# A change to a kernel

A Trainium2 kernel in raw Bass. Each change is traced through the code before it is run; then its result is given, and at the end why.

## The inputs

From the reference program:

~~~python
D_MODEL = 1024
BATCH = 1
SEQ = 512
DEPTH = 1
MLA_HEADS = 8
MLA_NOPE = 64
MLA_ROPE = 32
MLA_V = 64
MLA_Q_LORA = 512
MLA_KV_LORA = 256
DIL_HEADS = 8
DIL_HEAD_DIM = 64
DIL_PATTERNS = ((128, 1), (512, 4), (2048, 16))
DIL_WIDTH = DIL_HEADS * DIL_HEAD_DIM
MIX_WIDTH = MLA_HEADS * MLA_V + DIL_WIDTH
IN_COLS = MLA_Q_LORA + MLA_KV_LORA + MLA_ROPE + 3 * DIL_WIDTH
SPLITS = (MLA_Q_LORA,
          MLA_Q_LORA + MLA_KV_LORA,
          MLA_Q_LORA + MLA_KV_LORA + MLA_ROPE,
          MLA_Q_LORA + MLA_KV_LORA + MLA_ROPE + DIL_WIDTH,
          MLA_Q_LORA + MLA_KV_LORA + MLA_ROPE + 2 * DIL_WIDTH)
D_FF = 2816
CONV_WIDTH = 3
ROPE_THETA = 10000.0
EPS = 1e-6
Q_BLOCK = 128
NEG_INF = -1e30
DEPTH_2 = 2
MIX_WIDTH_2 = D_MODEL
DA_WIDTH = MIX_WIDTH_2 // 2
SC_WIDTH = MIX_WIDTH_2 // 4
LRU_WIDTH = MIX_WIDTH_2 - DA_WIDTH - SC_WIDTH
DA_HEAD_DIM = 64
DA_HEADS = DA_WIDTH // (2 * DA_HEAD_DIM)
NUM_BUCKETS = 32
MAX_DISTANCE = 128
SUBLN_EPS = 1e-5
SC_KERNEL = 3
def setup_inputs(seed=0):
    out = dict(first_inputs(seed))
    for name, value in second_inputs(seed + 1).items():
        if name != "x":
            out[name + "_2"] = value
    return out
def setup_inputs(seed=0):
    import zlib
    import numpy as np
    out = dict(_drawn_inputs(seed))
    spreads = {}
    factors = {'g_mix_norm': 5.883,
     'g_q_lat': 8.0,
     'g_kv_lat': 3.434,
     'g_mla_q_nope': 8.0,
     'g_mla_q_pe': 8.0,
     'g_mla_k_nope': 8.0,
     'g_mla_k_pe': 8.0,
     'g_dil_q': 8.0,
     'g_dil_k': 8.0,
     'b_conv': 4.054,
     'ffn1_norm_2': 4.244,
     'lam_k1_2': 5.199,
     'lam_k2_2': 8.0,
     'subln_gain_2': 20.081,
     'lru_conv_b_2': 113.392,
     'lru_ba_2': 200.0,
     'lru_bx_2': 200.0,
     'ffn2_norm_2': 6.284,
     'final_norm_2': 20.871,
     'lru_wa_2': 28.008,
     'lru_lambda_2': 25.312,
     'lru_conv_w_2': 8.0,
     'lru_wx_2': 8.0}
    for name, (base, spread) in spreads.items():
        noise = np.random.default_rng([zlib.crc32(name.encode()), seed]).standard_normal(out[name].shape)
        drawn = base * np.exp(spread * noise) if base else spread * noise
        out[name] = __import__('jax').numpy.asarray(drawn.astype(out[name].dtype))
    for name, factor in factors.items():
        out[name] = (out[name] * factor).astype(out[name].dtype)
    return out
~~~

## The kernel

This version passes the check below. Parts that the changes do not touch are left out, as marked.

~~~python
from contextlib import ExitStack
import math
import numpy as np
import concourse.bass as bass
from concourse import mybir
from concourse.alu_op_type import AluOpType as ALU
ACT = mybir.ActivationFunctionType
F32 = mybir.dt.float32
F32R = mybir.dt.float32r
I32 = mybir.dt.int32
P = 128
S = 512
# ... lines 13 to 15 left out
FT = FF // P
# ... lines 17 to 54 left out
STREAM = stream_order()
# ... lines 56 to 62 left out
        if f[0] == "2":
            out += [("in2" + f[1], n) for n in range(11)] + [("pad", f)] + [("w_out" + f[1], n) for n in range(4)]
        out += ffn_units(f)
    return out + [("pad", 0), ("pad", 1)]
STORED = {name: v for v, name in enumerate(stored_order())}
U_ALL = len(STORED)
def column_plan():
    at, n = {}, 0
    for name, w in (("c", 8), ("b_ada", 48), ("g_mix", 8), ("g_q_lat", 4), ("g_kv_lat", 2), ("g_q", 1),
                    ("g_k", 1), ("g_dq", 1), ("g_dk", 1), ("g_ffn", 8), ("w_conv0", 44), ("w_conv1", 44),
                    ("w_conv2", 44), ("b_conv", 44), ("final", 8), ("ffn1_0", 8), ("freq_dil", 1), ("freq_mla", 1)):
        at[name] = n
        n += w
    return at, n
def layer_plan():
    at, n = {}, 0
    for name, w in (("ffn1", 8), ("mix", 8), ("ffn2", 8), ("next", 8), ("subln", 1), ("sc_w", 6), ("lru_w", 8),
                    ("lru_b", 2), ("lambda", 2), ("ba", 2), ("bx", 2), ("lam", 4), ("lam_init", 1),
                    ("sub_scale", 1)):
        at[name] = n
        n += w
    return at, n
COL, NCOL = column_plan()
LCOL, NLCOL = layer_plan()
CONST = {name: n * P for n, name in enumerate(("ident", "ones", "perm64", "permq"))}
# ... lines 88 to 93 stand in the diff
C2 = float(np.round((TWO_PI - C1) * 2 ** 22) / 2 ** 22)
C3 = TWO_PI - C1 - C2
MAGIC = 1.5 * 2 ** 23
LOG_EXP = "natural_log_exp_and_others"
SUB_EPS = 1e-5
class Signals:
    def __init__(self, nc, ctx):
        self.nc, self.ctx = nc, ctx
        self.sems, self.count, self.value, self.built = {}, {}, {}, False
    def inc(self, kind, *step, by=1):
        if kind not in self.sems:
            self.sems[kind] = self.ctx.enter_context(self.nc.semaphore("s_" + kind))
        self.count[kind] = self.count.get(kind, 0) + by
        if self.built:
            assert self.value[step] == (kind, self.count[kind]), (kind, step)
        else:
            assert step not in self.value, step
            self.value[step] = (kind, self.count[kind])
        return self.sems[kind], by
    def land(self, kind, *step):
        return self.inc(kind, *step, by=16)
    def at(self, *step):
        if not self.built:
            return None, 0
        kind, v = self.value[step]
        return self.sems[kind], v
# ... lines 120 to 124 left out
def build(nc, wstream, ada_in, x_in, pos_in, cols_in, layer_in, const_in, strip_in, bucket_in, rel_in, lru_in, y_out):
    scratch = nc.dram_tensor("bias_by_distance", (8, 640), F32, kind="Internal").ap()
    strips_dram = nc.dram_tensor("bias_strips", (8, P, S), F32, kind="Internal").ap()
    with ExitStack() as ctx:
        sig = Signals(nc, ctx)
        inc, land, at = sig.inc, sig.land, sig.at
        top = [-(-nc.sbuf_base // 64) * 64]
        def place(name, shape, dt=F32, where=None):
            if where is None:
                where = top[0]
                top[0] += -(-int(np.prod(shape[1:])) * 4 // 32) * 32
                assert top[0] <= nc.sbuf_usable_end, name
# ... lines 137 to 143 left out
        big = top[0]
# ... lines 145 to 163 left out
        stat = [place(f"stat{s}", [P, 16]) for s in range(4)]
        ps = ctx.enter_context(nc.psum_tensor("ps", [P, 8, S], F32))
# ... lines 166 to 180 left out
        E = [region(f"E{s}", 33 + 2.5 * s, [P, PACKED]) for s in range(2)]
# ... lines 182 to 206 left out
        z2 = region("z2", 0, [P, FT, S])
        EE = [[region(f"EE{h}{m}", 22 + 5 * h + 2.5 * m, [P, PACKED]) for m in range(2)] for h in range(2)]
        PT2 = region("PTT", 32, [P, PACKED])
        vtok2 = region("vtok2", 34.5, [P, 4, P])
        strip2 = [[region(f"strip{h}{m}", 35.5 + 2 * h + m, [P, S]) for m in range(2)] for h in range(2)]
# ... lines 212 to 219 left out
        def bank(b, m=P, n=S, lo=0):
# ... lines 221 to 235 left out
        def tiny(h, n):
            at_ = 28 * (h % 2) + 4 * n
            return sel[:, at_:at_ + 4]
# ... lines 239 to 263 left out
        def pe_program(pe):
# ... lines 265 to 344 left out
            def kv_weights(kt, e, at_, m):
                return tuple(by_heads(w[N_KVB % 2])[:, kt, e, at_:at_ + m] for w in (whi, wlo))
# ... lines 347 to 376 left out
            def statistics(t):
# ... lines 378 to 394 left out
                ins.then_inc(*inc("stat", "stat", t))
            def turn(t):
                tile, rows, by, _, _ = source(t)
# ... lines 398 to 406 left out
            def scale(t, b, *free):
                for step in free:
                    pe.wait_ge(*at(*step))
# ... lines 410 to 426 left out
            def head_scores(h, *free):
                for step in free:
                    pe.wait_ge(*at(*step))
# ... lines 430 to 437 left out
                if h > 0:
                    pe.wait_ge(*at("top", h - 1))
                for i in Q_ORDER:
                    b, off, _ = QAT[i]
                    ins = pe.matmul(ps[:, b, off:off + P * (i + 1)], q[lo:lo + d, P * i:P * (i + 1)],
                                    key[lo:lo + d, 0:P * (i + 1)], start=True, stop=True)
                ins.then_inc(*inc("scores", "scores", h))
# ... lines 445 to 452 left out
            def head_turn(h, banks):
                pe.wait_ge(*at("exp", h))
                for b in banks:
# ... lines 456 to 461 left out
                    for j in range(4):
                        if KAT[j][0] == b:
                            for i in range(j, 4):
                                src, to = QAT[i][2] + P * j, KAT[j][1] + P * (i - j)
                                ins = pe.transpose(ps[:, (3, 4, 3)[b], to:to + P], E[h % 2][:, src:src + P], C("ident"))
                    ins.then_inc(*inc("turn", "turn", h, b))
            def head_mix(h, *free):
                e = h % 2
                for step in free:
                    pe.wait_ge(*at(*step))
# ... lines 472 to 487 left out
            def z_half(j, half, b, *free):
# ... lines 489 to 491 left out
                for step in free:
                    pe.wait_ge(*at(*step))
# ... lines 494 to 565 left out
            head_scores(8, ("top", 7))
# ... lines 567 to 577 left out
            def wo_rest(c, kts, *free):
                u = N_WO + 2 + c // 4
                pe.wait_ge(*at("lo", u))
                for step in free:
                    pe.wait_ge(*at(*step))
# ... lines 583 to 586 left out
            for h in range(8, HEADS):
# ... lines 588 to 599 left out
                if h == HEADS - 1:
                    wo_rest(0, (0, 1, 2), ("top", h), ("out_lo", 6))
# ... lines 602 to 656 left out
                        ins.then_inc(*inc("unit", "unit", u))
            feed_forward("c", "conv", [("x_wo", 0), ("x_wo", 1), ("x_wo", 2), ("x_wo", 4)], False)
            def layer(l):
                before = "x_c" if l == 0 else "x_20"
                feed_forward(f"1{l}", f"1{l}", [(before, 4 + n) for n in range(4)], True)
                in2 = [UNIT[f"in2{l}", n] for n in IN2_ORDER]
                for c in range(2):
                    for m in range(2):
                        pe.wait_ge(*at(f"x_1{l}", 4 + 2 * c + m))
                    unit(in2[c], (2 * c, 2 * c + 1), (lambda kt: ("a", f"in2{l}", kt)) if c == 0 else None, a_parts)
                    if c == 0:
                        pe.wait_ge(*at("added", f"in2{l}", DT - 1))
                        total(6, f"in2{l}")
                def quarter(n):
                    c, m, half = 2 + n // 4, n // 2 % 2, n % 2
                    u = in2[c]
                    if n % 4 == 0:
                        pe.wait_ge(*at("lo", u))
                    if n == 0:
                        pe.wait_ge(*at("rstd", f"in2{l}"))
                    if n % 2 == 0 and n >= 4:
                        pe.wait_ge(*at("z2", l, 2 * IN2_ORDER[c - 1] + m))
                    for kt in range(4 * half, 4 * half + 4):
                        ins = mm3(bank(6 + m), u % 2, kt * 2 + m, P, ahi[:, kt, :], alo[:, kt, :], kt == 0, kt == DT - 1)
                    if n % 4 == 3:
# ... lines 682 to 701 stand in the diff
                        pe.wait_ge(*at(*step))
                    for j in range(4):
                        ins = pe.transpose(ps[:, 4, P * j:P * (j + 1)], z2[:, 8 + h, P * j:P * (j + 1)], C("ident"))
                    ins.then_inc(*inc("values", "values2", l, h))
                def turn(h, banks, *free):
                    for step in free:
                        pe.wait_ge(*at(*step))
                    for b in banks:
                        pe.wait_ge(*(at("turned2", l, h, 0) if b == 2 else at("prob2", l, h)))
                        for j in range(4):
                            if KAT[j][0] == b:
                                for i in range(j, 4):
                                    src, to = QAT[i][2] + P * j, KAT[j][1] + P * (i - j)
                                    ins = pe.transpose(ps[:, (3, 4, 3)[b], to:to + P], EE[h % 2][0][:, src:src + P], C("ident"))
                        ins.then_inc(*inc("turn", "turn2", l, h, b))
                def mix(h):
                    pe.wait_ge(*at("vtok2", l, h))
                    if h > 0:
                        pe.wait_ge(*at("mixed_lo", l, h - 1))
                    for i in range(4):
                        if i < 3:
                            pe.wait_ge(*at("turned2", l, h, i))
                        for j in range(i + 1):
                            src = KAT[j][2] + P * (i - j)
                            ins = pe.matmul(ps[:, 5, P * i:P * (i + 1)], PT2[:, src:src + P], vtok2[:, j, :], start=(j == 0), stop=(j == i))
# ... lines 727 to 732 left out
                def lru_gates(f, *free):
                    pe.wait_ge(*at("lru_x", l, f))
                    pe.wait_ge(*at("bd", LAYERS - 1))
                    for step in free:
                        pe.wait_ge(*at(*step))
                    pe.matmul(bank(3), bd[l][:, f, :], W[0][:], start=True, stop=True).then_inc(*inc("gate_mm", "gate_mm", l, f, 0))
                    pe.matmul(bank(4), bd[l][:, 2 + f, :], W[0][:], start=True, stop=True).then_inc(*inc("gate_mm", "gate_mm", l, f, 1))
                def out_part(c):
                    u = UNIT[f"wout{l}", c // 4]
                    pe.wait_ge(*at("lo", u))
                    if c < 2:
                        pe.wait_ge(*at("z2", l, 20 + c))
# ... lines 745 to 765 left out
                scores(0, 0)
                quarter(1)
                quarter(2)
                scores(0, 1)
# ... lines 770 to 775 left out
                scores(1, 0)
# ... lines 777 to 781 left out
                scores(1, 1)
# ... lines 783 to 790 left out
                scores(2, 0)
# ... lines 792 to 796 left out
                scores(2, 1)
# ... lines 798 to 805 left out
                scores(3, 0)
# ... lines 807 to 810 left out
                scores(3, 1)
# ... lines 812 to 840 left out
        def act_program(act):
# ... lines 842 to 848 left out
            def root(b, key):
                if key == "x":
                    act.wait_ge(*at("total", key))
                    act.activation(rstd[:], bank(b), ACT.Sqrt, bias=EPS, scale=1.0 / D).then_inc(*inc("total_read", "total_read", key))
# ... lines 853 to 857 left out
                act.activation(rstd[:], rstd[:], ACT.Exp, scale=-0.5).then_inc(*inc("total_read", "total_read", key))
# ... lines 859 to 871 left out
            def modulated(key, g, sh):
                for j in range(DT):
                    act.wait_ge(*at("scaled", key, j))
                    act.activation(ahi[:, j, :], tmp[j % 4][:], ACT.Identity, bias=mod[:, sh + j:sh + j + 1])\
# ... lines 876 to 907 left out
            for l in range(LAYERS):
# ... lines 909 to 912 left out
                act.activation(a[:, 8:10], a[:, 8:10], ACT.Exp, scale=-1.0).then_inc(*inc("decay_act", "decay_e", l))
            act.wait_ge(*at("lam_sum"))
            for l in range(LAYERS):
                ins = act.activation(lsmall[l][:, 2:4], ps[:, 6, 2 * l:2 * l + 2], ACT.Exp)
# ... lines 917 to 935 left out
            for n, (cos, sin) in enumerate(((cos_dq, sin_dil), (cos_q, sin_mla))):
# ... lines 937 to 940 left out
                act.activation(cos[:], tmp[n][:], ACT.Sin, bias=HALF_PI, scale=-1.0).then_inc(*inc("table", "table", n))
# ... lines 942 to 955 left out
            def squares(t, rows, b):
                n = NORMED.index(t)
                if n >= 2:
                    act.wait_ge(*at("stat", NORMED[n - 2]))
# ... lines 960 to 962 left out
            def projected(t):
# ... lines 964 to 967 left out
                else:
                    tile, rows, _, _, _ = source(t)
# ... lines 970 to 979 left out
            def head_seed(kind, b, n, out, bias):
                act.wait_ge(*at("stat", {"q": ("qp", 1), "kv": ("kn", 3), "z": ("z", 7)}[kind]))
                act.activation(out[0:n, :], ps[0:n, b, :], ACT.Ln, bias=bias).then_inc(*inc("head_seed", "head_log", kind))
                act.wait_ge(*at("head_log", kind))
                act.activation(out[0:n, :], out[0:n, :], ACT.Exp, scale=-0.5).then_inc(*inc("head_seed", "head_seed", kind))
# ... lines 985 to 1006 left out
            def head_exp(h):
                act.wait_ge(*at("top", h))
                st, e = stat[h % 2], E[h % 2]
                for i in Q_ORDER:
                    w = slice(QAT[i][2], QAT[i][2] + P * (i + 1))
                    ins = act.activation(e[:, w], e[:, w], ACT.Exp, bias=st[:, 4 + i:5 + i], accum_out=st[:, 8 + i:9 + i])
                ins.then_inc(*inc("exp", "exp", h))
# ... lines 1014 to 1018 left out
            def head_turned(h):
                if h >= 1:
                    act.wait_ge(*at("mix", h - 1))
                for b, w, to in ((0, 512, 0), (1, 512, 512), (2, 256, 1024)):
                    act.wait_ge(*at("turn", h, b))
                    act.activation(PT[:, to:to + w], ps[:, (3, 4, 3)[b], 0:w], ACT.Copy).then_inc(*inc("turned", "turned", h, b))
# ... lines 1025 to 1071 left out
            def convolved(f, i, m, off):
                j = 2 * i + m + off * FT
                b = 2 * off + m
                if m == 0:
                    act.wait_ge(*at("unit", UNIT[("up" if off else "gate") + f, i]))
                if i > 0:
                    act.wait_ge(*(at("product", f, i - 1, m) if off else at("hidden", f, 2 * i - 2 + m)))
                elif off == 0:
                    act.wait_ge(*at("a", "conv", DT - 2 + m))
                act.activation(tmp[b][:], bank(b), ACT.Identity, bias=col("b_conv", j), scale=col("w_conv2", j))\
                    .then_inc(*inc("conv_1", "conv_1", f, i, off, m))
# ... lines 1083 to 1089 left out
                        for m in range(2):
                            convolved(f, i, m, 0)
                    if i == 0:
                        act.preload_act_table(ACT.Silu)
                    for m in range(2):
                        act.wait_ge(*at("gate_out", f, i, m))
                        act.activation(tmp[m][:], tmp[m][:], ACT.Silu).then_inc(*inc("silu", "silu", f, i, m))
                    split(v + 2)
                    if f == "c":
                        for m in range(2):
                            convolved(f, i, m, 1)
                    for m in range(2):
                        act.wait_ge(*at("product" if f == "c" else "up_out", f, i, m))
                        act.activation(hhi[:, 2 * i + m, :], tmp[m][:], ACT.Copy).then_inc(*inc("h_hi", "h_hi", f, 2 * i + m))
                for c in range(4):
                    for part in range(3):
                        u = UNIT["down" + f, 3 * c + part]
                        if u + 2 < len(UNITS):
                            split(u + 2)
                    residual("x_" + f, gain, sum_key, None, 2 * c)
            feed_forward("c", "10", lambda j: ffn_gain("c", j))
            def layer(l):
                feed_forward(f"1{l}", f"in2{l}", lambda j: ffn_gain(f"1{l}", j), f"1{l}")
                k = UNIT[f"in2{l}", IN2_ORDER[0]]
                split(k + 2)
                root(6, f"in2{l}")
                act.preload_act_table_set(LOG_EXP)
                split(k + 3)
                def exp(h, m):
                    act.wait_ge(*at("top2", l, h, m))
                    st, e = stat[2 * (h % 2) + m], EE[h % 2][m]
                    for i in Q_ORDER:
                        w = slice(QAT[i][2], QAT[i][2] + P * (i + 1))
                        ins = act.activation(e[:, w], e[:, w], ACT.Exp, bias=st[:, 4 + i:5 + i], accum_out=st[:, 8 + i:9 + i])
                    ins.then_inc(*inc("exp", "exp2", l, h, m))
                def values(h):
                    act.wait_ge(*at("values2", l, h))
                    if h > 0:
                        act.wait_ge(*at("mix2", l, h - 1))
                    act.activation(vtok2[:], ps[:, 4, :].rearrange("p (j d) -> p j d", j=4), ACT.Copy).then_inc(*inc("vtok", "vtok2", l, h))
                def turned(h):
                    if h > 0:
                        act.wait_ge(*at("mix2", l, h - 1))
                    for b, w, to in ((0, 512, 0), (1, 512, 512), (2, 256, 1024)):
                        act.wait_ge(*at("turn2", l, h, b))
                        act.activation(PT2[:, to:to + w], ps[:, (3, 4, 3)[b], 0:w], ACT.Copy).then_inc(*inc("turned", "turned2", l, h, b))
                def sub_square(h):
                    act.wait_ge(*at("mix2", l, h))
                    if h > 0:
                        act.wait_ge(*at("sub_sq", l, h - 1))
                    for i in range(4):
                        ins = act.activation(sq[0][:, P * i:P * (i + 1)], ps[:, 5, P * i:P * (i + 1)], ACT.Square, accum_out=tiny(h, SUM)[:, i:i + 1])
                    ins.then_inc(*inc("sub_sq", "sub_sq", l, h))
                def sub_seed(h):
                    act.wait_ge(*at("sub_mean", l, h))
                    act.activation(tiny(h, LOG), tiny(h, MEAN), ACT.Ln, scale=1.0 / P).then_inc(*inc("sub_seed", "sub_log", l, h))
                    act.wait_ge(*at("sub_log", l, h))
                    act.activation(tiny(h, SEED), tiny(h, LOG), ACT.Exp, scale=-0.5).then_inc(*inc("sub_seed", "sub_seed", l, h))
                def head_out(h):
                    act.wait_ge(*at("features", l, h))
                    act.activation(mixed_parts(h)[0], bank(5), ACT.Copy, scale=lsmall[l][:, 6:7]).then_inc(*inc("mixed_hi", "mixed_hi", l, h))
                def split_mixed(n):
                    act.wait_ge(*at("mixed", l, n))
                    act.activation(mixed_parts(n)[0], z2[:, MIXED_AT[n], :], ACT.Copy).then_inc(*inc("mixed_hi", "mixed_hi", l, n))
                def lru_in(f):
                    act.wait_ge(*at("z2", l, 12 + f))
                    if f > 0:
                        act.wait_ge(*at("scan", l, f - 1))
                    act.activation(W[0][:], z2[:, 12 + f, :], ACT.Identity, bias=lcol(l, "lru_b", f), scale=lcol(l, "lru_w", 6 + f))\
                        .then_inc(*inc("lru_1", "lru_1", l, f))
                def lru_gates(f):
# ... lines 1161 to 1163 left out
                    act.activation(W[1][:], bank(3), ACT.Sigmoid, bias=lcol(l, "ba", f))
                    act.wait_ge(*at("gate_mm", l, f, 1))
                    act.activation(W[2][:], bank(4), ACT.Sigmoid, bias=lcol(l, "bx", f)).then_inc(*inc("gate_x", "gate_x", l, f))
# ... lines 1167 to 1169 left out
                    act.activation(W[3][:], W[1][:], ACT.Exp, scale=nsp).then_inc(*inc("tanh", "tanh", l, f))
# ... lines 1171 to 1175 left out
                def conv_in(f):
                    act.wait_ge(*at("conv_p", l, f))
                    act.activation(z2[:, 16 + f, :], z2[:, 18 + f, :], ACT.Copy, scale=lcol(l, "sc_w", 4 + f)).then_inc(*inc("sc_1", "sc_1", l, f))
                def gelu(f):
                    act.wait_ge(*at("z2", l, 20 + f))
                    if f > 0:
                        act.wait_ge(*at("mixed", l, 6))
                    act.activation(tmp[2][:], z2[:, 20 + f, :], ACT.Gelu_apprx_tanh).then_inc(*inc("gelu", "gelu", l, f))
                exp(0, 0)
                exp(0, 1)
# ... lines 1186 to 1188 left out
                exp(1, 0)
# ... lines 1190 to 1192 left out
                exp(1, 1)
# ... lines 1194 to 1198 left out
                exp(2, 0)
# ... lines 1200 to 1202 left out
                exp(2, 1)
# ... lines 1204 to 1209 left out
                exp(3, 0)
                split(k + 9)
                values(2)
                exp(3, 1)
# ... lines 1214 to 1249 left out
        def dve_program(dve):
# ... lines 1251 to 1254 left out
            def root(key):
# ... lines 1256 to 1265 left out
                dve.scalar_tensor_tensor(rstd[:], sq[1][:], 1.5, rstd[:], ALU.add, ALU.mult).then_inc(*inc("rstd", "rstd", key))
            def clear(key):
                dve.memset(rstd[:], D * 1e-6 / P).then_inc(*inc("clear", "clear", key))
            def add_square(key, j):
                dve.wait_ge(*at("x_sq", key, j))
                dve.wait_ge(*(at("added", key, j - 1) if j else at("clear", key)))
                dve.tensor_tensor(rstd[:], rstd[:], sq[j % 2][:], ALU.add).then_inc(*inc("added", "added", key, j))
            def residual(step, name, scale, gain, sum_key, j0):
                dve.wait_ge(*at(*step))
                if sum_key == "end" and j0 == DT - 2:
                    j = DT - 2
                    dve.scalar_tensor_tensor(x[:, j, :], bank(2), scale(j), x[:, j, :], ALU.mult, ALU.add).then_inc(*inc("x", name, j))
                    add_square("end", j)
                    dve.wait_ge(*at("unit", len(UNITS) - 1))
                    dve.scalar_tensor_tensor(x[:, j + 1, :], bank(3), scale(j + 1), x[:, j + 1, :], ALU.mult, ALU.add)\
                        .then_inc(*inc("x", name, j + 1))
                    return
                for m in range(2):
                    dve.scalar_tensor_tensor(x[:, j0 + m, :], bank(2 * (j0 // 2 % 2) + m), scale(j0 + m), x[:, j0 + m, :], ALU.mult, ALU.add)\
# ... lines 1285 to 1293 left out
            def modulated(key, root_key, n_gain, g, sh):
                dve.wait_ge(*at("rstd", root_key))
                dve.wait_ge(*at("gain", n_gain))
                for j in range(DT + 1):
# ... lines 1298 to 1302 left out
                    if j > 0:
                        n = j - 1
                        dve.wait_ge(*at("a_hi", key, n))
                        dve.scalar_tensor_tensor(alo[:, n, :], tmp[n % 4][:], mod[:, sh + n:sh + n + 1], ahi[:, n, :].bitcast(F32),
                                                 ALU.add, ALU.subtract).then_inc(*inc("a", "a", key, n))
            def scaled_gain(n, g, c):
                dve.tensor_scalar(gcol[:, 8 * n:8 * n + 8], mod[:, c:c + 8], 1.0, None, ALU.add).then_inc(*inc("gain", "gain_1", n))
# ... lines 1310 to 1312 left out
            def ada_acc(a):
# ... lines 1314 to 1319 left out
                for kt in range(DT):
# ... lines 1321 to 1325 left out
                    else:
                        dve.wait_ge(*at("ada_part", a, kt - 2))
                        dve.scalar_tensor_tensor(y, w, c, y, ALU.mult, ALU.add).then_inc(*inc("ada_part", "ada_part", a, kt))
            def ada_out(a, b, lo):
                dve.wait_ge(*at("ada_mm", a))
                dve.tensor_tensor(mod[:, 2 * a:2 * a + 2], ps[:, b, lo:lo + 2], cols[:, COL["b_ada"] + 2 * a:COL["b_ada"] + 2 * a + 2], ALU.add)\
# ... lines 1332 to 1347 left out
            for l in range(LAYERS):
                a = lsmall[l]
                dve.wait_ge(*at("decay_e", l))
                dve.tensor_scalar(a[:, 10:12], a[:, 8:10], 1.0, None, ALU.add).then_inc(*inc("decay", "decay_1", l))
# ... lines 1352 to 1356 left out
            dve.tensor_tensor(mod[:, 0:16], ps[:, 7, 0:16], cols[:, COL["b_ada"]:COL["b_ada"] + 16], ALU.add).then_inc(*inc("mod", "mod_early"))
# ... lines 1358 to 1364 left out
            dve.scalar_tensor_tensor(dist[:, 0:512], ps[0:8, 0, :], 8.0, onehot[0:8, 640:1152], ALU.mult, ALU.add)
            dve.scalar_tensor_tensor(dist[:, 512:640], ps[0:8, 1, 0:128], 8.0, onehot[0:8, 1152:1280], ALU.mult, ALU.add)\
# ... lines 1367 to 1371 left out
            def angle(n):
# ... lines 1373 to 1375 left out
                dve.tensor_scalar(m, a, 1.0 / TWO_PI, MAGIC, ALU.mult, ALU.add).then_inc(*inc("angle", "turns_m", n))
                dve.wait_ge(*at("turns_m", n))
                dve.tensor_scalar(m, m, -MAGIC, None, ALU.add).then_inc(*inc("angle", "turns", n))
                dve.wait_ge(*at("turns", n))
                for i, c in enumerate((C1, C2, C3)):
                    dve.scalar_tensor_tensor(a, m, -c, a, ALU.mult, ALU.add).then_inc(*inc("angle", "reduced", n, i))
# ... lines 1382 to 1406 left out
            for l in range(LAYERS):
                a = lsmall[l]
                dve.wait_ge(*at("decay_1", l))
                dve.tensor_scalar(a[:, 14:16], a[:, 10:12], -1.0, None, ALU.add).then_inc(*inc("decay", "decay_d", l))
# ... lines 1411 to 1413 left out
                dve.tensor_tensor(a[:, 14:16], a[:, 14:16], a[:, 16:18], ALU.add).then_inc(*inc("decay", "decay_n", l))
# ... lines 1415 to 1417 left out
                dve.tensor_tensor(a[:, 12:14], a[:, 12:14], a[:, 16:18], ALU.add).then_inc(*inc("decay", "decay_t0", l))
# ... lines 1419 to 1430 left out
                dve.tensor_tensor(a[:, 4:5], a[:, 4:5], lcol(l, "lam_init"), ALU.add).then_inc(*inc("decay", "lam", l))
                dve.wait_ge(*at("lam", l))
                dve.tensor_scalar(a[:, 5:6], a[:, 4:5], -1.0, None, ALU.mult).then_inc(*inc("decay", "lam_neg", l))
            def sine(t):
                _, rows, _, _, sin = source(t)
# ... lines 1436 to 1440 left out
            def head_root(kind, b, n, r, bias):
                y, t = r[0:n, :], newton[0:n, :]
                dve.wait_ge(*at("head_seed", kind))
                dve.wait_ge(*at("stat", {"q": ("qp", 1), "kv": ("kn", 3), "z": ("z", 7)}[kind]))
                for step, a, c, b_, op in (("square", y, -0.5, y, ALU.mult), ("error", ps[0:n, b, :], bias, t, ALU.add)):
                    dve.scalar_tensor_tensor(t, a, c, b_, op, ALU.mult).then_inc(*inc("r", "r_" + step, kind))
                    dve.wait_ge(*at("r_" + step, kind))
                dve.scalar_tensor_tensor(y, t, 1.5, y, ALU.add, ALU.mult).then_inc(*inc("r", "r", kind))
            def head(t, b):
                dve.wait_ge(*at("scale", t))
                tile, rows, _, _, _ = source(t)
                if t[0] in ("qn", "kn"):
# ... lines 1453 to 1455 left out
                    for e in range(2):
                        w = slice(64 * e, 64 * e + 64)
                        ins = dve.scalar_tensor_tensor(out[0:64, 2 * t[1] + e, :], tile[w], gains[w, n:n + 1], ps[w, b, :], ALU.mult, ALU.mult)
                elif t[0] == "qp":
                    dve.wait_ge(*at("roped", t))
                    for i in range(4):
                        w = slice(32 * i, 32 * i + 32)
# ... lines 1463 to 1503 left out
            def head_top(h):
                dve.wait_ge(*at("scores", h))
# ... lines 1506 to 1509 left out
                st = stat[h % 2]
                for i in Q_ORDER:
                    b, off, to = QAT[i]
                    w = P * (i + 1)
                    dve.tensor_tensor_reduce(out=E[h % 2][:, to:to + w], in0=ps[:, b, off:off + w], in1=strip_row[:, S - w:S],
                                             scale=96.0 ** -0.5 if h < 8 else 64.0 ** -0.5, scalar=-3e38, op0=ALU.add, op1=ALU.max,
                                             accum_out=st[:, i:i + 1]).then_inc(*inc("row_max", "row_max", h, i))
                dve.wait_ge(*at("row_max", h, Q_ORDER[-1]))
                dve.tensor_scalar(st[:, 4:8], st[:, 0:4], -1.0, None, ALU.mult).then_inc(*inc("top", "top", h))
            def head_sum(h):
                dve.wait_ge(*at("exp", h))
                if h >= 4:
                    dve.wait_ge(*at("otok", h // 2 - 2))
                dve.reciprocal(row_r(h // 2).rearrange("p (i e) -> p e i", e=2)[:, h % 2, :], stat[h % 2][:, 8:12]).then_inc(*inc("row_r", "row_r", h))
# ... lines 1524 to 1562 left out
            def x_wo(c):
# ... lines 1564 to 1569 left out
                dve.scalar_tensor_tensor(x[:, j, :], bank(6 if c < 8 else WO_BANK[j]), mod[:, 16 + j:17 + j], x[:, j, :], ALU.mult, ALU.add)\
# ... lines 1571 to 1608 left out
            def convolve(f, i, off):
                for d, w in ((1, "w_conv1"), (2, "w_conv0")):
                    for m in range(2):
                        j, b = 2 * i + m + off * FT, 2 * off + m
                        dve.wait_ge(*(at("conv_1", f, i, off, m) if d == 1 else at("conv_2", f, i, off, m)))
                        dve.scalar_tensor_tensor(tmp[b][:, d:], bank(b, n=S - d), col(w, j), tmp[b][:, d:], ALU.mult, ALU.add)\
                            .then_inc(*(inc("conv", "conv_2", f, i, off, m) if d == 1 else
                                        inc("conv", "up_out" if off else "gate_out", f, i, m)))
# ... lines 1617 to 1649 left out
                                .then_inc(*inc("up_out", "up_out", f, i, m))
                    for m in range(2):
                        dve.wait_ge(*at("h_hi", f, 2 * i + m))
                        if f == "c" and i == 0:
                            dve.wait_ge(*at("scratch"))
                        dve.tensor_tensor(hlo[:, 2 * i + m, :], tmp[m][:], hhi[:, 2 * i + m, :].bitcast(F32), ALU.subtract)\
                            .then_inc(*inc("hidden", "hidden", f, 2 * i + m))
                dve.wait_ge(*at("silu_r" if f != "c" else "silu", f, HALF - 1, 1))
                clear(sum_key)
                if f == "c":
                    dve.wait_ge(*at("mod", U_ADA - 1))
                for c in range(4):
                    for part in range(3):
                        u = UNIT["down" + f, 3 * c + part]
                        if u + 2 < len(UNITS):
                            split(u + 2)
                    residual(("unit", u) if u < len(UNITS) - 1 else ("end_mm",), "x_" + f, lambda j: ffn_scale(f, j), None if sum_key == "end" else (lambda j: ffn_gain(f, j)), sum_key, 2 * c)
            feed_forward("c", "10")
            def layer(l):
                feed_forward(f"1{l}", f"in2{l}", f"1{l}")
                k = UNIT[f"in2{l}", IN2_ORDER[0]]
                def z_out(t):
                    n, m = IN2_ORDER.index(t // 2), t % 2
                    if n < 2:
                        dve.wait_ge(*at("unit", k + n))
# ... lines 1675 to 1695 stand in the diff
                    dve.wait_ge(*at("exp2", l, h, 1))
                    dve.wait_ge(*at("lam_neg", l))
                    dve.reciprocal(st1[:, 12:16], st1[:, 8:12]).then_inc(*inc("row_sum_r", "row_sum_r2", l, h))
                    dve.scalar_tensor_tensor(tiny(h, FLOOR), st0[:, 8:12], P * SUB_EPS, st0[:, 8:12], ALU.mult, ALU.mult)\
                        .then_inc(*inc("row_sum_r", "floor", l, h))
                    dve.wait_ge(*at("row_sum_r2", l, h))
                    dve.scalar_tensor_tensor(st0[:, 12:16], st0[:, 8:12], lsmall[l][:, 5:6], st1[:, 12:16], ALU.mult, ALU.mult)\
                        .then_inc(*inc("minus_lam", "minus_lam", l, h))
                    dve.wait_ge(*at("minus_lam", l, h))
                    for i in Q_ORDER:
                        w = slice(QAT[i][2], QAT[i][2] + P * (i + 1))
                        ins = dve.scalar_tensor_tensor(E0[:, w], E1[:, w], st0[:, 12 + i:13 + i], E0[:, w], ALU.mult, ALU.add)
                    ins.then_inc(*inc("prob", "prob2", l, h))
                def sub_mean(h):
                    dve.wait_ge(*at("sub_sq", l, h))
                    dve.wait_ge(*at("floor", l, h))
                    dve.tensor_tensor(tiny(h, MEAN), tiny(h, SUM), tiny(h, FLOOR), ALU.add).then_inc(*inc("sub_mean", "sub_mean", l, h))
                def sub_scale(h):
                    y = tiny(h, SEED)
                    dve.wait_ge(*at("sub_seed", l, h))
                    dve.tensor_tensor(tiny(h, SQUARE), y, y, ALU.mult).then_inc(*inc("sub_mean", "sub_y2", l, h))
                    dve.wait_ge(*at("sub_y2", l, h))
                    dve.scalar_tensor_tensor(tiny(h, SQUARE), tiny(h, MEAN), -0.5 / P, tiny(h, SQUARE), ALU.mult, ALU.mult)\
                        .then_inc(*inc("sub_mean", "sub_my2", l, h))
                    dve.wait_ge(*at("sub_my2", l, h))
                    dve.scalar_tensor_tensor(tiny(h, SCALE), tiny(h, SQUARE), 1.5, y, ALU.add, ALU.mult).then_inc(*inc("sub_mean", "sub_scale", l, h))
# ... lines 1722 to 1731 left out
                def split_mixed(n):
                    hi, lo = mixed_parts(n)
                    dve.wait_ge(*at("mixed_hi", l, n))
                    dve.tensor_tensor(lo, z2[:, MIXED_AT[n], :], hi.bitcast(F32), ALU.subtract).then_inc(*inc("mixed_lo", "mixed_lo", l, n))
                def lru_in(f):
                    dve.wait_ge(*at("lru_1", l, f))
                    for d in range(1, 4):
                        if d > 1:
                            dve.wait_ge(*at("lru_tap", l, f, d - 1))
                        dve.scalar_tensor_tensor(W[0][:, d:], z2[:, 12 + f, 0:S - d], lcol(l, "lru_w", 2 * (3 - d) + f), W[0][:, d:],
                                                 ALU.mult, ALU.add)\
                            .then_inc(*(inc("lru_x", "lru_tap", l, f, d) if d < 3 else inc("lru_x", "lru_x", l, f)))
                def lru_mult(f):
# ... lines 1745 to 1748 left out
                    dve.scalar_tensor_tensor(th, r, 1.0, th, ALU.add, ALU.mult).then_inc(*inc("gate_dve", "mult_0", l, f))
                    dve.wait_ge(*at("mult_0", l, f))
                    dve.tensor_scalar(th, th, -1.0, 2.0 ** -116, ALU.mult, ALU.max).then_inc(*inc("gate_dve", "mult", l, f))
                def lru_scan(f):
# ... lines 1753 to 1756 left out
                    dve.tensor_tensor_scan(z2[:, 12 + f, :], W[3][:], W[2][:], 0.0, ALU.mult, ALU.add).then_inc(*inc("scan", "scan", l, f))
                def conv_out(f):
                    dve.wait_ge(*at("sc_1", l, f))
                    for d in range(1, 3):
                        if d > 1:
                            dve.wait_ge(*at("sc_tap", l, f, d - 1))
                        dve.scalar_tensor_tensor(z2[:, 16 + f, d:], z2[:, 18 + f, 0:S - d], lcol(l, "sc_w", 2 * (2 - d) + f), z2[:, 16 + f, d:],
                                                 ALU.mult, ALU.add)\
                            .then_inc(*inc("sc_tap", "sc_tap", l, f, d))
                    dve.wait_ge(*at("sc_tap", l, f, 2))
                    dve.tensor_tensor(z2[:, 14 + f, :], z2[:, 16 + f, :], z2[:, 14 + f, :], ALU.mult).then_inc(*inc("mixed", "mixed", l, 4 + f))
                def gated(f):
                    dve.wait_ge(*at("gelu", l, f))
                    dve.wait_ge(*at("scan", l, f))
                    dve.tensor_tensor(z2[:, 12 + f, :], tmp[2][:], z2[:, 12 + f, :], ALU.mult).then_inc(*inc("mixed", "mixed", l, 6 + f))
                def x_part(c):
                    u = UNIT[f"wout{l}", c // 4]
                    dve.wait_ge(*(at("unit", u) if c % 4 == 3 else at("out_part", l, c)))
                    dve.tensor_tensor(x[:, c, :], bank(OUT_BANK[c]), x[:, c, :], ALU.add).then_inc(*inc("x_part", "x_part2", l, c))
# ... lines 1776 to 1783 left out
                top(0, 0)
                z_out(8)
                top(0, 1)
# ... lines 1787 to 1790 left out
                top(1, 0)
# ... lines 1792 to 1796 left out
                top(1, 1)
# ... lines 1798 to 1803 left out
                top(2, 0)
# ... lines 1805 to 1809 left out
                top(2, 1)
# ... lines 1811 to 1816 left out
                top(3, 0)
# ... lines 1818 to 1822 left out
                top(3, 1)
# ... lines 1824 to 1869 left out
        def pool_program(pool):
# ... lines 1871 to 1889 left out
            pool.tensor_tensor(own[0:10, 3:4], C("ident")[0:10, 8:9], C("ident")[0:10, 9:10], ALU.add).then_inc(*inc("constants", "own_a"))
            pool.wait_ge(*at("own_a"))
            pool.tensor_scalar(KV_EPS, own[0:10, 3:4], 1e-6 - 1e-12, 1e-12, ALU.mult, ALU.add)
            pool.tensor_scalar(Q_EPS, C("ident")[0:17, 16:17], 1e-6 - 1e-12, 1e-12, ALU.mult, ALU.add).then_inc(*inc("constants", "own"))
# ... lines 1894 to 1898 left out
            def rotate(t):
                tile, rows, _, cos, _ = source(t)
# ... lines 1901 to 1906 left out
                pool.tensor_tensor(tile, tile, tmp[n % 2][0:rows, :], ALU.add).then_inc(*inc("rotated", "roped", t))
# ... lines 1908 to 1915 left out
            for j in range(8):
                rotate(("z", j))
            pool.wait_ge(*at("top", 7))
            pool.dma_start(strip_row[:], strip_in[1]).then_inc(*land("d_dil", "strip", 1))
            def strip(l, h, m):
                pool.wait_ge(*at("strips"))
                pool.dma_start(strip2[h % 2][m][:], strips_dram[2 * h + m]).then_inc(*land(f"d_strip{h % 2}{m}", "strip2", l, h, m))
            def feed_forward(f):
                if f == "c":
                    return
                for i in range(HALF):
                    for m in range(2):
                        pool.wait_ge(*at("silu", f, i, m))
                        pool.tensor_tensor(tmp[m][:], tmp[m][:], rstd[:], ALU.mult).then_inc(*inc("silu_r", "silu_r", f, i, m))
            def layer(l):
                feed_forward(f"1{l}")
                pool.wait_ge(*at(f"x_1{l}", DT - 1))
                for h in range(2):
                    for m in range(2):
                        strip(l, h, m)
                def lru_gx(f):
                    pool.wait_ge(*at("gate_x", l, f))
                    pool.tensor_tensor(W[2][:], W[2][:], W[0][:], ALU.mult).then_inc(*inc("lru_gx", "lru_gx", l, f))
                def conv_p(f):
                    pool.wait_ge(*at("z2", l, 16 + f))
                    pool.wait_ge(*at("z2", l, 18 + f))
                    pool.tensor_tensor(z2[:, 18 + f, :], z2[:, 16 + f, :], z2[:, 18 + f, :], ALU.mult).then_inc(*inc("conv_p", "conv_p", l, f))
                for m in range(2):
                    pool.wait_ge(*at("top2", l, 0, m))
                    strip(l, 2, m)
                for m in range(2):
                    pool.wait_ge(*at("top2", l, 1, m))
                    strip(l, 3, m)
                lru_gx(0)
                lru_gx(1)
                conv_p(0)
                conv_p(1)
                feed_forward(f"2{l}")
            for l in range(LAYERS):
                layer(l)
        def sp_program(sp):
            def load(v):
                name, slot, sem = STREAM[v], raw[v % 2], f"ld{v % 2}"
                if v >= 2:
                    gone = STREAM[v - 2]
                    sp.wait_ge(*(at("ada_part", gone[1], DT - 1) if gone[0] == "ada" else at("lo", UNIT[gone])))
                if name[0] == "wo" or name[0][:4] == "wout":
                    pair, half = name[1] % 2, name[1] // 2 if name[0] == "wo" else 1 - name[1] // 2
                    for n in range(2):
                        sp.dma_start(slot[:, 8 * n:8 * n + 8, :], wstream[STORED["w_o" + name[0][2:], 2 * pair + n]][:, 8 * half:8 * half + 8, :])\
                            .then_inc(*(land(sem, "raw", v) if n else land(sem, "raw_half", v)))
                else:
                    sp.dma_start(slot[:], wstream[STORED[name]]).then_inc(*land(sem, "raw", v))
            for a in range(ADA_EARLY):
                if a == 6:
                    load(0)
                sp.dma_start(early[:, a], ada_in[a]).then_inc(*land(f"d_side{a}", "early", a))
            for v in range(1, len(STREAM)):
                load(v)
            for j, n in ((0, 2), (2, 2), (4, 2), (6, 1), (7, 1)):
# ... lines 1976 to 1981 left out
        for program, _ in programs:
# ... lines 1983 to 1985 left out
        for program, engine in programs:
# ... lines 1987 to 2007 left out
def stream_of(v, ada_at):
# ... lines 2009 to 2018 left out
    def pairs(a, b, off):
        for j in range(HALF):
            order = [(kt, 256 * j + P * m, P) for kt in range(DT) for m in range(2)]
            parts.append(blocks_of(a, order))
            parts.append(blocks_of(b, [(kt, c + off, w) for kt, c, w in order]))
# ... lines 2024 to 2026 left out
    tiles = list(range(12)) + [18, 19] + list(range(12, 18)) + [20, 21]
# ... lines 2028 to 2081 left out
def kernel(**inputs):
# ... lines 2083 to 2098 left out
    for l in range(LAYERS):
# ... lines 2100 to 2102 left out
        lam_init = 0.8 - 0.6 * math.exp(-0.3 * l)
# ... lines 2104 to 2135 left out
~~~

## The check

Each version is built for the chip and then run in the instruction-level simulator with its race detector on. The run must end, and the outputs must be finite and agree with the reference within bounds. A version can fail by a data race, a semaphore race, a deadlock, NaN or inf, wrong values, a read of memory that it has not written, or a refusal by the build. The simulator fills memory that was never written with NaN and refuses most reads of bytes that still belong to an earlier tile.

## Change 1, to the kernel above

~~~diff
--- before.py
+++ after.py
@@ -88,6 +88,9 @@
 QAT = {3: (0, 0, 0), 2: (1, 0, 512), 0: (1, 384, 896), 1: (2, 0, 1024)}
 KAT = {0: (0, 0, 0), 1: (1, 0, 512), 3: (1, 384, 896), 2: (2, 0, 1024)}
 Q_ORDER = (3, 2, 0, 1)
+MAP_AT = {(0, 3): (0, 0), (1, 3): (1, 0), (0, 2): (2, 0), (1, 2): (0, 0),
+          (0, 1): (1, 0), (1, 0): (0, 384), (0, 0): (2, 384), (1, 1): (1, 256)}
+MAP_STEP = (((0, 3), (1, 3)), ((0, 2), (1, 2), (0, 1), (1, 0), (0, 0), (1, 1)))
 PACKED = 1280
 TWO_PI = 2 * math.pi
 C1 = 6.28125
@@ -682,20 +685,18 @@
                         ins.then_inc(*inc("unit", "unit", u))
                     elif half:
                         ins.then_inc(*inc("tile_mm", "z2_mm", l, 2 * IN2_ORDER[c] + m))
-                def scores(h, m):
-                    lo = 64 * m
-                    if m == 0:
+                def scores(h, step):
+                    if step == 0:
                         pe.wait_ge(*at("z2", l, h))
                         pe.wait_ge(*at("z2", l, 4 + h))
-                    if h == 0 and m == 0:
-                        pe.wait_ge(*at("z2", l, 5))
-                    else:
-                        pe.wait_ge(*at("top2", l, *((h, 0) if m else (h - 1, 1))))
-                    for i in Q_ORDER:
-                        b, off, _ = QAT[i]
-                        ins = pe.matmul(ps[:, b, off:off + P * (i + 1)], z2[lo:lo + 64, h, P * i:P * (i + 1)],
-                                        z2[lo:lo + 64, 4 + h, 0:P * (i + 1)], start=True, stop=True)
-                    ins.then_inc(*inc("scores", "scores2", l, h, m))
+                        pe.wait_ge(*(at("top2", l, h - 1, 1) if h else at("z2", l, 5)))
+                    for m, i in MAP_STEP[step]:
+                        if step and i == 2:
+                            pe.wait_ge(*at("row_max2", l, h, 1, 3))
+                        b, off = MAP_AT[m, i]
+                        lo, w = 64 * m, P * (i + 1)
+                        ins = pe.matmul(ps[:, b, off:off + w], z2[lo:lo + 64, h, P * i:w], z2[lo:lo + 64, 4 + h, 0:w], start=True, stop=True)
+                    ins.then_inc(*inc("scores", "scores2", l, h, step))
                 def values(h, *free):
                     pe.wait_ge(*at("z2", l, 8 + h))
                     for step in free:
@@ -1675,21 +1676,24 @@
                     else:
                         dve.wait_ge(*(at("unit", k + n) if m else at("z2_mm", l, t)))
                     dve.tensor_tensor(z2[:, t, :], bank(2 * n + m if n < 2 else 6 + m), rstd[:], ALU.mult).then_inc(*inc("z2", "z2", l, t))
-                def top(h, m):
+                def top(h, step):
                     slot = h % 2
-                    dve.wait_ge(*at("scores2", l, h, m))
-                    dve.wait_ge(*at("strip2", l, h, m))
-                    if h >= 2 and m == 0:
+                    dve.wait_ge(*at("scores2", l, h, step))
+                    if h >= 2 and step == 0:
                         dve.wait_ge(*at("turn2", l, h - 2, 2))
-                    st, e = stat[2 * slot + m], EE[slot][m]
-                    for i in Q_ORDER:
-                        b, off, to = QAT[i]
-                        w = P * (i + 1)
-                        dve.tensor_tensor_reduce(out=e[:, to:to + w], in0=ps[:, b, off:off + w], in1=strip2[slot][m][:, S - w:S],
-                                                 scale=0.125, scalar=-3e38, op0=ALU.add, op1=ALU.max, accum_out=st[:, i:i + 1])\
-                            .then_inc(*inc("row_max", "row_max2", l, h, m, i))
-                    dve.wait_ge(*at("row_max2", l, h, m, Q_ORDER[-1]))
-                    dve.tensor_scalar(st[:, 4:8], st[:, 0:4], -1.0, None, ALU.mult).then_inc(*inc("top", "top2", l, h, m))
+                    for m in range(2):
+                        if step == 0:
+                            dve.wait_ge(*at("strip2", l, h, m))
+                        st, e = stat[2 * slot + m], EE[slot][m]
+                        for i in (3,) if step == 0 else (2, 0, 1):
+                            b, off = MAP_AT[m, i]
+                            w, to = P * (i + 1), QAT[i][2]
+                            dve.tensor_tensor_reduce(out=e[:, to:to + w], in0=ps[:, b, off:off + w], in1=strip2[slot][m][:, S - w:S],
+                                                     scale=0.125, scalar=-3e38, op0=ALU.add, op1=ALU.max, accum_out=st[:, i:i + 1])\
+                                .then_inc(*inc("row_max", "row_max2", l, h, m, i))
+                        if step:
+                            dve.wait_ge(*at("row_max2", l, h, m, 1))
+                            dve.tensor_scalar(st[:, 4:8], st[:, 0:4], -1.0, None, ALU.mult).then_inc(*inc("top", "top2", l, h, m))
                 def prob(h):
                     st0, st1 = stat[2 * (h % 2)], stat[2 * (h % 2) + 1]
                     E0, E1 = EE[h % 2]
~~~

### Trace

1. The diff, hunk by hunk.
- Constants: `MAP_AT` gives each (map m, query block i) a bank and column. `MAP_STEP` puts (0,3),(1,3) in step 0 and the other six in step 1.
- PE `scores(h, step)`: PSUM banks 0 to 2, reads of z2 tiles h and 4+h, waits on `z2`, `top2` and now `row_max2`, increment `scores2`.
- DVE `top(h, step)`: reads banks 0 to 2 and both strips, writes `EE[slot][m]` and `stat[2*slot+m]`, increments `row_max2`. `top2` for both maps is now raised only in step 1.

2. PSUM columns. Step 0 uses bank 0 [0,512) and bank 1 [0,512). Step 1 uses bank 2 [0,384) and [384,512), bank 0 [0,384) and [384,512), bank 1 [0,256) and [256,512). Each bank ends at 512 fp32, which is 2 KiB, and no two blocks of a step overlap. Every matmul is `start=True, stop=True`. When (1,0) clears the bits of bank 0 after (1,2), the Trainium skill (PSUM page) says that only bits are cleared, so the data of (1,2) stays.

3. Does step 1 overwrite scores before they are read? The first two pairs, (0,2) and (1,2), both meet `pe.wait_ge(*at("row_max2", l, h, 1, 3))`. DVE raises `row_max` for (0,3), then for (1,3), so the second count covers the reads of banks 0 and 1. Bank 2 of head h-1 was read before `top2(h-1, 1)`, which step 0 awaits. At h=0 the wait `z2(l, 5)` is kept. For head 1 the same holds with `top2(0, 1)`, and for head 3 with `top2(2, 1)`. DVE reads step 1 only after `scores2(h, 1)`, which the last matmul raises. No TensorE write meets a DVE read in one bank.

4. Row tiles: map 0 sits on partitions 0 to 63 and map 1 on 64 to 127. Can two row tiles write one bank at once? In step 1, bank 0 gets only map 1 and bank 2 only map 0. Bank 1 gets (0,1) and, two instructions later, (1,1). Between them (0,0) uses the same rows as (0,1), so it streams after it. The Trainium skill (TensorE page) has matmuls start and end in program order, so (1,1) starts no earlier than (0,0), hence behind (0,1)'s stream. A write-drain overlap is not shown.

5. Names and counts. `row_max2(l,h,m,i)` is raised once for each of the eight pairs: i=3 in step 0, (2,0,1) in step 1. `at("row_max2", l, h, m, 1)` names the last block of each map, and its count also covers i=3 of step 0. So the negation of `st[:, 0:4]` reads four finished maxima. `scores2(l,h,0)` and `(l,h,1)` both exist, and only one engine raises each kind here.

6. Output slices: `QAT[i][2]` gives 0, 512, 896, 1024 with widths 512, 384, 128, 256, for 1280 in all, as `exp` reads them. The strip slice `S - w:S` is unchanged. The `tensor_tensor_reduce` takes one PSUM input and one SBUF input, as before.

7. Reuse of EE, stat and strips. For h=2, step 0 waits `turn2(l, 0, 2)`. That follows `prob2(0)`, which reads both maps and is itself behind `exp2(l, 0, 1)` on ACT's queue. Both strips are awaited in step 0. Pool overwrites strip (2,m) after `top2(0,m)`, which stands behind every read of that map. Head 2's strips need only `top2(0, 0)` and `top2(0, 1)`, both past by then, so Pool closes no cycle.

8. The moved signal. `top2(l,h,0)` used to be raised by `top(h, 0)`. It now comes out of `top(h, 1)`, which waits `scores2(h, 1)`. ACT's `exp(h, 0)` opens with `act.wait_ge(*at("top2", l, h, m))`. Everything ACT does behind `exp(h, 0)` is therefore held until PE has run `scores(h, 1)` and DVE has reached `top(h, 1)`. Does anything between the two calls on PE or DVE need that ACT work?

9. Head 0. PE has `quarter(1)`, `quarter(2)` between the calls, DVE has `z_out(8)`, and ACT has exp(0,0) directly followed by exp(0,1). `z_out(8)` needs quarter 1, which precedes `scores(0,1)`. No cycle.

10. Head 3. ACT runs `exp(3, 0)`, `split(k + 9)`, `values(2)`, `exp(3, 1)`. PE has four unprinted lines between its scores calls and DVE five between its top calls. A DVE `split(k + 9)` there needs ACT's high half of unit k+9, if the low part is formed as in `split_mixed` (lo = value - hi after `mixed_hi`). The chain would be: DVE split waits for ACT split, behind `exp(3,0)`, behind `top2(3,0)`, raised in `top(3,1)`, behind that DVE split. A PE `mix(2)` there would close the same loop through `vtok2(2)`.

11. How likely is such a line? ACT has done splits k+2 and k+3 before exp(0,0) and does k+9 after exp(3,0). Splits k+4 to k+8 fall in the five gaps after exp(0,1), exp(1,0), exp(1,1), exp(2,0) and exp(2,1), an average of one per gap. DVE's gaps hold 4, 5, 6, 5, 6 and 5 lines, room for two `z_out` calls and a split each. DVE and ACT call `split(u + 2)` at matching places in `feed_forward`. A DVE split lagging behind `top(h,1)` would avoid the loop. The deciding lines for heads 1 to 3 are left out.

12. Weighing. PSUM layout, bank reuse, semaphore counts and stat reuse close in steps 2 to 7. The riskiest new access is the step 1 write into banks 0 and 1, closed by the `row_max2(l, h, 1, 3)` wait. What remains open is the delayed `top2(l, h, 0)` against an unchanged ACT order that puts weight splits and `values` behind `exp(h, 0)`. The forecast leans slightly to a circular wait among ACT, DVE and PE at head 1 or later. It cannot be certain from the printed lines, and a pass remains a real possibility.

Verdict before the run: it deadlocks (chance of passing: 46 in 100).

### Result

The version failed with a data race.

~~~text
PsumBankConflict: PSUM bank conflict (core 0): PE WRITE(ps) and the earlier PE WRITE(ps) both use PSUM bank 1, partitions 0-31, and nothing orders them: the earlier instruction is PE instruction #4726 and engine PE is only synchronized with PE instructions through #4699. PSUM collision: two Tensor Engine matmuls from different row tiles (stationary operands at SBUF partitions 0 and 64, tiling mode 64x128) write the same PSUM bank quadrant (partitions 0-127 and 0-127) without ordering. The PE array runs different row tiles of one tiling mode concurrently; on trn2 this is NRT error 1004 (PSUM_COLLISION) at 4 or more fp32 columns per matmul and silently wrong sums at 1-2 columns.
Prior Instruction I-8464 :  PE Matmult out=[dt.float32@ps_set+512:[[4096, 128], [1, 256]]] in=[dt.float32@z2_137_set+2048:[[11264, 64], [1, 256]], dt.float32@z2_137_set+128:[[11264, 64], [1, 128]]] start_tensor_calc=True stop_tensor_calc=True tile_size=(64, 128) tile_position=(0, 0) 
Current Instruction I-8467 :  PE Matmult out=[dt.float32@ps_set+768:[[4096, 128], [1, 256]]] in=[dt.float32@z2_137_set+722944:[[11264, 64], [1, 256]], dt.float32@z2_137_set+721024:[[11264, 64], [1, 128]]] start_tensor_calc=True stop_tensor_calc=True tile_size=(64, 128) tile_position=(64, 0)  update:S[s_scores]++1
~~~

## Trying a fix

The message names two writes of PSUM bank 1 from row tiles 0 and 64. I-8464 is PE #4726, with 128 stationary and 256 moving columns at `ps` offset 512: pair (0,1). I-8467 writes 256 columns at 768 and raises `s_scores`: pair (1,1). PE had seen its own work only through #4699. `MAP_AT` puts both pairs in bank 1, and `MAP_STEP` issues them in one step with only (1,0) and (0,0) between. Issue order does not separate row tiles, so step 4 leaned on too little. Each map needs 768 columns in step 1, so three 512-column banks force a shared one. The repair must make (1,1) wait for completion of (0,1). Banks 0 and 2 hold one map each in step 1; reuse across steps follows `row_max2`, reuse across heads `top2`.

~~~diff
--- before.py
+++ after.py
@@ -694,7 +694,11 @@
                         if step and i == 2:
                             pe.wait_ge(*at("row_max2", l, h, 1, 3))
+                        if (m, i) == (1, 1):
+                            pe.wait_ge(*at("scores2_row", l, h))
                         b, off = MAP_AT[m, i]
                         lo, w = 64 * m, P * (i + 1)
                         ins = pe.matmul(ps[:, b, off:off + w], z2[lo:lo + 64, h, P * i:w], z2[lo:lo + 64, 4 + h, 0:w], start=True, stop=True)
+                        if (m, i) == (0, 1):
+                            ins.then_inc(*inc("scores", "scores2_row", l, h))
                     ins.then_inc(*inc("scores", "scores2", l, h, step))
                 def values(h, *free):
~~~

The increment sits on matmul (0,1) itself, so PE's wait orders (1,1) after its write. The extra count enters `scores` after the `row_max2` wait, hence after DVE's step 0 wait, and later targets follow from `inc`. The race struck at head 0, so the delayed `top2(l, h, 0)` of steps 8 to 11 is still untested. A circular wait through ACT's queue at heads 1 to 3 is the main remaining risk. Chance of passing: 56 in 100.

The patched version deadlocked.

~~~text
DeadlockException: Deadlock detected!
simulate(): machine quiescent with 23 timeline(s) still parked — deadlock:
  core 0 I-17257: parked on SemWait { wait: SyncWait { sync_type: semaphore, id: 125, ant_name: Some("s_hi"), wait_mode: sem_ge_imm, wait_value: Some(96), wait_reg: None }, receive_overhead_ns: 7 }
  core 0 I-17259: parked on DeviceAcquire { device: Engine { engine: DVE, component: WAIT_STAGE }, role: OTHER, parts: DeviceParts { mask: 65535, mode: 0 } }
  core 0 I-17261: parked on DeviceAcquire { device: Engine { engine: DVE, component: WAIT_STAGE }, role: OTHER, parts: DeviceParts { mask: 65535, mode: 0 } }
  core 0 I-1814: parked on DeviceAcquire { device: Engine { engine: Activation, component: WAIT_STAGE }, role: OTHER, parts: DeviceParts { mask: 65535, mode: 0 } }
[cut]
~~~

### A second try, on top of the first

The first try's cause held: the bank 1 conflict is gone, and the circular wait that it hid now shows. The message parks I-17257 on `s_hi` at 96, with DVE's wait stage held behind it and Activation's also held; the rest is cut. `top2` for map 0 now rises in `top(h, 1)`, yet `exp(h, 0)` still waits for it ahead of other ACT work, at head 3 `split(k + 9)` and `values(2)`. Likely a left-out DVE split between `top(h, 0)` and `top(h, 1)` needs such an ACT split: the loop of step 10. ACT must reach that work without `top2(l, h, 0)`. `prob` waits for `exp2(l, h, 1)`, so `exp(h, 0)` can stand directly before `exp(h, 1)`. Heads 1 to 3 share the slip; head 0 is already so.

~~~diff
--- before.py
+++ after.py
@@ -1192,8 +1192,8 @@
                 values(0)
                 turned(0)
-                exp(1, 0)
                 split(k + 5)
                 sub_square(0)
                 sub_seed(0)
+                exp(1, 0)
                 exp(1, 1)
                 split(k + 6)
@@ -1202,8 +1202,8 @@
                 lru_in(0)
                 turned(1)
-                exp(2, 0)
                 split(k + 7)
                 sub_square(1)
                 sub_seed(1)
+                exp(2, 0)
                 exp(2, 1)
                 lru_gates(0)
@@ -1213,7 +1213,7 @@
                 lru_sqrt(0)
                 lru_in(1)
-                exp(3, 0)
                 split(k + 9)
                 values(2)
+                exp(3, 0)
                 exp(3, 1)
                 sub_square(2)
~~~

ACT's splits and values no longer stand behind the late signal, and each exponential pair waits where the second one always did. The `exp` counts keep their order. The risks are a left-out wait on `top2(l, h, 0)` or `exp2(l, h, 0)`, and left-out ACT work that relied on the moved wait to order its tiles. The printed `split_mixed`, `values` and `turned` carry their own waits, so a pass is likely. Chance of passing: 80 in 100.

The patched version passed the check.

The pass confirms that the wait on `scores2_row` and the earlier ACT work together clear both faults; no chip ran it. The patch cures: the two row tiles are ordered, and the ACT calls that stood between `exp(h, 0)` and `exp(h, 1)` now come before the wait for the late signal. It gives up `exp(h, 0)` running before that work at heads 1 to 3. The DVE split was a guess at left-out lines, as was "Heads 1 to 3 share the slip"; no head's move was tested alone.

## Why change 1 failed

The deciding rule stands in the message and on the PSUM page of the Trainium skill: different row tiles may not write one bank at once, and software must synchronize them. Before the change, each call wrote one map, and a wait on `top2` stood between maps.

The second fault follows another rule: an engine's queue stops at a wait that is not met, so a signal may not be moved behind work that needs something later in the waiting queue. Before the change `top(h, 0)` raised the signal itself.

A chip may meet the first fault too: the PSUM page measured error 1004 for such writes at 4 or more columns. Whether this spacing, with two matmuls between, really collides was not run.

The trace in hindsight. Step 4 found the exact pair and dismissed it: "(1,1) starts no earlier than (0,0), hence behind (0,1)'s stream". It took the order of starts, through (0,0) on the same rows, in place of a wait on the completion of (0,1). The TensorE page shows matmuls on different rows overlapping, with starts about 4 ns apart, and the message counts only synchronization. The step left a "write-drain overlap" open, yet step 12 listed the PSUM layout as closed. Step 12 also called the step 1 write into banks 0 and 1 "the riskiest new access" and took it as closed by the `row_max2(l, h, 1, 3)` wait; that wait orders DVE's reads before the writes, not the two TensorE writes of bank 1 with each other. Step 4 also says "two instructions later"; two stand between, so (1,1) is the third.

The deadlock forecast was not the first failure, but it was sound: once the race was cured, the run deadlocked, with a wait on `s_hi` among those parked. Step 8 named the moved signal. Step 10's chain fits the message, and the pass after the ACT calls moved supports it; the DVE line itself is not printed, and the part of the message shown names neither the engine of the `s_hi` wait nor the head.

To carry over. When matmuls from different row tiles of one tiling mode, as here with stationary operands at SBUF partitions 0 and 64, write one PSUM bank in the same quadrant, see that a wait on the completion of the earlier tile's write or an explicit drain stands before the later tile's write. Disjoint columns and matmul issue order do not replace that wait or drain. When a signal is raised later than before, also list what stands behind its wait in the waiting engine's queue, and check that nothing ahead of the new signal needs it.
